# A change to a kernel

A Trainium2 kernel in Tile. Each change is traced through the code before it is run; then its result is given, and at the end why.

## The inputs

From the reference program:

~~~python
D_MODEL = 2048
BATCH = 1
SEQ = 512
DEPTH = 1
GRID_W = 64
MIX_WIDTH = D_MODEL
MLA_HEADS = 8
MLA_NOPE = 128
MLA_ROPE = 64
MLA_V = 128
MLA_Q_RANK = 512
MLA_KV_RANK = 256
ROPE_THETA = 10000.0
NA_HEADS = 8
NA_HEAD_DIM = 128
NA_ROWS_MAX = 8
NA_COLS = 16
D_FF = 4 * D_MODEL
Q_BLOCK = 128
NORM_EPS = 1e-6
MLA_WIDTH = MLA_HEADS * MLA_V
NA_WIDTH = NA_HEADS * NA_HEAD_DIM
MLA_QK = MLA_NOPE + MLA_ROPE
IN_COLS = MLA_Q_RANK + MLA_KV_RANK + MLA_ROPE + 3 * NA_WIDTH
kernel_name = "hybrid_mla_natten_sqrelu_block"
_drawn_inputs = setup_inputs
def setup_inputs(seed: int = 0) -> dict:
    key = jax.random.key(seed)
    ks = jax.random.split(key, 20)
    f32 = jnp.float32
    def nrm(k, shape, scale):
        return jax.random.normal(k, shape, f32) * scale
    def gain(k, n):
        return 1.0 + 0.02 * jax.random.normal(k, (DEPTH, n), f32)
    return {
        "x": jax.random.normal(ks[0], (BATCH, SEQ, D_MODEL), f32),
        "attn_norm_g": gain(ks[1], D_MODEL),
        "w_in": nrm(ks[2], (DEPTH, D_MODEL, IN_COLS), D_MODEL ** -0.5),
        "q_norm_g": gain(ks[3], MLA_Q_RANK),
        "w_uq": nrm(ks[4], (DEPTH, MLA_Q_RANK, MLA_HEADS * MLA_QK), MLA_Q_RANK ** -0.5),
        "kv_norm_g": gain(ks[5], MLA_KV_RANK),
        "w_ukv": nrm(ks[6], (DEPTH, MLA_KV_RANK, MLA_HEADS * (MLA_NOPE + MLA_V)), MLA_KV_RANK ** -0.5),
        "na_rpb": nrm(ks[7], (DEPTH, NA_HEADS, 2 * NA_ROWS_MAX - 1, 2 * NA_COLS - 1), 0.5),
        "mla_out_norm_g": gain(ks[8], MLA_WIDTH),
        "na_out_norm_g": gain(ks[9], NA_WIDTH),
        "w_out": nrm(ks[10], (DEPTH, MIX_WIDTH, D_MODEL), MIX_WIDTH ** -0.5),
        "mlp_norm_g": gain(ks[11], D_MODEL),
        "w_ff1": nrm(ks[12], (DEPTH, D_MODEL, D_FF), D_MODEL ** -0.5),
        "w_ff2": nrm(ks[13], (DEPTH, D_FF, D_MODEL), (1.5 * D_FF) ** -0.5),
        "final_norm_g": 1.0 + 0.02 * jax.random.normal(ks[14], (D_MODEL,), f32),
    }
def setup_inputs(seed=0):
    import zlib
    import numpy as np
    out = dict(_drawn_inputs(seed))
    spreads = {}
    factors = {'q_norm_g': 5.861,
     'kv_norm_g': 3.314,
     'mla_out_norm_g': 5.713,
     'na_out_norm_g': 5.424,
     'mlp_norm_g': 4.31,
     'final_norm_g': 2.8}
    for name, (base, spread) in spreads.items():
        noise = np.random.default_rng([zlib.crc32(name.encode()), seed]).standard_normal(out[name].shape)
        drawn = base * np.exp(spread * noise) if base else spread * noise
        out[name] = __import__('jax').numpy.asarray(drawn.astype(out[name].dtype))
    for name, factor in factors.items():
        out[name] = (out[name] * factor).astype(out[name].dtype)
    return out
~~~

## The kernel

This version passes the check below. Parts that the changes do not touch are left out, as marked.

~~~python
from contextlib import ExitStack
import numpy as np
import concourse.bass as bass
import concourse.tile as tile
from concourse import mybir
from concourse.masks import make_identity
from concourse._compat import with_exitstack
F32 = mybir.dt.float32
F32R = mybir.dt.float32r
AF = mybir.ActivationFunctionType
ALU = mybir.AluOpType
AX = mybir.AxisListType
PSUM = bass.MemoryType.PSUM
P = 128
D = 2048
S = 512
NM = S // P
DFF = 8192
QR, KVR, RP = 512, 256, 64
NCC = QR + KVR + RP
H = 8
QK = 192
EPS = 1e-6
MLA_SCALE = QK ** -0.5
NA_SCALE = 128 ** -0.5
UNIT = 1024
CH = [512] + [1024] * 7 + [512]
NSP = 3
G_MLP, G_Q, G_KV, G_A, G_N, G_IN, G_END = 0, 16, 20, 22, 30, 38, 54
@with_exitstack
def block_kernel(ctx, tc, x, xT, w_c, w_ckv, w_qkv, w_uqn, w_uqr, w_ukv, rpb, gcols, w_out, w_ff1, w_ff2, w_ff2s, g_fin,
                 cs, mask, out):
    nc = tc.nc
    KD = D // P
    stacks = {}
    def open_pool(name, bufs=1, **kw):
        e = ExitStack()
        p = e.enter_context(tc.tile_pool(name=name, bufs=bufs, **kw))
        stacks[name] = e
        return p
    def close_pool(name):
        stacks.pop(name).close()
    const = open_pool("const", side="left")
# ... lines 44 to 46 left out
    def mmt(name):
        return ps_mm.tile([P, 512], F32, name=name, tag="mm", bufs=4)
    def sct(name):
        return ps_ax.tile([P, 512], F32, name=name, tag="sc", bufs=2)
# ... lines 51 to 54 left out
    def raw_unit(src, name):
        n = src.shape[-1]
        raw = wp.tile([P, UNIT], F32, name=name + "r", tag="raw", bufs=3)
        nc.sync.dma_start(out=raw[:, :n], in_=src)
        return raw[:, :n]
    def unit_bufs(name):
        return [wp.tile([P, UNIT], F32R, name=f"{name}{t}", tag=t, bufs=4) for t in ("hi", "lo")]
    def unit(src, k, name):
        raw = raw_unit(src, name)
        n = src.shape[-1]
        u = [t[:, :n] for t in unit_bufs(name)]
        split(u[0], u[1], raw)
        return [t.rearrange("p (k n) -> p k n", k=k) for t in u]
    def split(hi, lo, src, scale=None):
        if scale is None:
            nc.scalar.copy(hi, src)
            nc.vector.tensor_tensor(out=lo, in0=src, in1=hi.bitcast(F32), op=ALU.subtract)
        else:
            nc.scalar.activation(hi, src, AF.Copy, scale=scale)
            nc.vector.scalar_tensor_tensor(out=lo, in0=src, scalar=scale, in1=hi.bitcast(F32),
                                           op0=ALU.mult, op1=ALU.subtract)
    def mm3(ps, a, b, first, last):
        (ah, al), (bh, bl) = a, b
        nc.tensor.matmul(ps, ah, bh, start=first, stop=False)
        nc.tensor.matmul(ps, ah, bl, start=False, stop=False)
        nc.tensor.matmul(ps, al, bh, start=False, stop=last)
    def scaled_copy(i, dst, src, scale):
        if i % 2 == 0:
# ... lines 83 to 88 stand in the diff
    nc.gpsimd.memset(nhalf, -0.5)
    ones = const.tile([P, P], F32, name="ones")
    nc.gpsimd.memset(ones, 1.0)
# ... lines 92 to 216 stand in the diff
    bvar = (0, 1, 1, 2)
# ... lines 218 to 260 stand in the diff
            st = na.tile([P, 3], F32, name=f"nst{h}_{i}", tag="nst", bufs=6)
            nc.vector.tensor_reduce(out=st[:, 0:1], in_=pd, axis=AX.X, op=ALU.max, negate=True)
            nc.scalar.activation(pd, pd, AF.Exp, bias=st[:, 0:1], scale=1.0, accum_out=st[:, 1:2])
            nc.vector.reciprocal(out=st[:, 2:3], in_=st[:, 1:2])
            nc.vector.tensor_scalar(out=pd, in0=pd, scalar1=st[:, 2:3], scalar2=None, op0=ALU.mult)
            tp = trt(f"nt{h}_{i}")
# ... lines 267 to 281 stand in the diff
        else:
            nc.scalar.activation(sq, po, AF.Square)
            nc.gpsimd.tensor_tensor(out=ss, in0=ss, in1=sq, op=ALU.add)
        nc.scalar.dma_start(out=dst[h * P:(h + 1) * P, :], in_=og)
    def token_rstd(ss, col, name):
        t = trt(name)
        for m in range(NM):
# ... lines 289 to 346 stand in the diff
        return uq, unit(w_ukv[0, p], 2, f"wk{p}")
    def mla_qk(h, uq, u):
        h2 = h % 2
        pq = mmt(f"mq{h}")
        for k in range(4):
            mm3(pq, pair(uq, k, slice(h2 * P, (h2 + 1) * P)), tuple(c[:, k] for c in cq), k == 0, k == 3)
        qq = [att.tile([P, S], F32R, name=f"mqs{h}_{j}", tag=f"mq{j}", bufs=2) for j in range(2)]
        split(qq[0], qq[1], pq)
        pk = mmt(f"mk{h}")
        for k in range(2):
            mm3(pk, pair(u, k, slice(h2 * 256, h2 * 256 + 128)), tuple(c[:, k] for c in ckv), k == 0, k == 1)
        kk = [att.tile([P, S], F32R, name=f"mks{h}_{j}", tag=f"mk{j}", bufs=2) for j in range(2)]
        split(kk[0], kk[1], pk)
        return qq, kk
    def mla_v(p, u):
        v = [att.tile([P, NM, 256], F32R, name=f"mv{p}_{j}", tag=f"mv{j}", bufs=2) for j in range(2)]
        for m in range(NM):
            pv_ = mmt(f"mvp{p}_{m}")
# ... lines 365 to 369 left out
    def mla_attn(p, h2, q, k, v):
        h = 2 * p + h2
        po = pvt(f"mo{h}")
        for half in range(2):
            pT = [att.tile([P, NM, 256], F32R, name=f"mpt{h}_{half}_{j}", tag=f"mpt{j}", bufs=2) for j in range(2)]
            for qh in range(2):
# ... lines 376 to 381 left out
                st = att.tile([P, 4], F32, name=f"mst{h}_{i}", tag="mst", bufs=6)
                nc.vector.reduce_max(out=st[:, 0:1], in_=sp, axis=AX.X)
                nc.vector.tensor_scalar(out=st[:, 1:2], in0=st[:, 0:1], scalar1=-MLA_SCALE, scalar2=None, op0=ALU.mult)
                pb = att.tile([P, S], F32, name=f"mp{h}_{i}", tag="mp", bufs=3)
# ... lines 386 to 393 left out
            for b in range(NM):
                mm3(po[:, half * 256:(half + 1) * 256], tuple(t[:, b, h2 * P:(h2 + 1) * P] for t in v),
                    tuple(t[:, b] for t in pT), b == 0, b == NM - 1)
        finish_head(att, po, h, G_A, ssa, a_d, "a")
    wts, vs, qks = {}, {}, {}
    def mla_proj(h):
        p = h // 2
        if h % 2 == 0:
            wts[p] = mla_weights(p)
        qks[h] = mla_qk(h, *wts[p])
        if h % 2 == 0:
            vs[p] = mla_v(p, wts[p][1])
    mla_proj(0)
# ... lines 407 to 415 stand in the diff
        return [iop.tile([P, UNIT], F32R, name=f"{name}_{j}", tag=f"io{j}", bufs=4) for j in range(2)]
    def load_T(src, i, name):
        t = [v.rearrange("p (k n) -> p k n", k=2) for v in iot(f"{name}{i}")]
        raw = wp.tile([P, UNIT], F32, name=f"{name}{i}r", tag="raw", bufs=3)
        rv = raw.rearrange("p (k n) -> p k n", k=2)
        nc.sync.dma_start(out=rv, in_=src.rearrange("(h p) n -> p h n", p=P)[:, 2 * i:2 * i + 2, :])
        split(t[0], t[1], rv)
        return t
    def out_half(aT, koff, n, evac, after=None, before=None):
        ps = [mmt(f"wo{koff}_{n}_{m}") for m in range(NM)]
# ... lines 426 to 438 left out
    X = []
# ... lines 440 to 443 left out
    def swap_pools():
# ... lines 445 to 448 left out
        X.extend([xpool.tile([P, 512], F32, name=f"X{n}_{m}") for m in range(NM)] for n in range(4))
# ... lines 450 to 453 left out
        def ev(m, ps, n=n):
# ... lines 455 to 457 left out
    ops1 = open_pool("ops1", side="right")
    hrp = open_pool("hrp", side="right")
    hr = hrp.tile([P, 8, S], F32, name="hr")
    hs_ = [hrp.tile([P, S], F32, name=f"hs{m}") for m in range(NM)]
    x_d = [tc.dram_tile([S, 512], F32, name=f"x_d{n}") for n in range(4)]
    ssx = const.tile([P, NM, 4], F32, name="ssx")
    ST = 48
    A = {k: [None, None] for k in ("a11", "a12", "a22", "s1", "s2", "s3", "s4")}
    def opt(pool, nm, g):
        if pool is iop:
            A[nm][g] = [v.rearrange("p (k n) -> p k n", k=4) for v in iot(f"{nm}_{g}")]
# ... lines 469 to 476 stand in the diff
        lo_, hi_ = hr[:, 4 * g:4 * g + 4, :256], hr[:, 4 * g:4 * g + 4, 256:]
        if n < 2:
            for j in range(4):
                nc.scalar.activation(hr[:, 4 * g + j], t[j], AF.Copy, scale=gks[j])
            o = opt(pools, "a11", g)
            split(o[0], o[1], lo_)
            TT(lo_, lo_, hi_, ALU.subtract)
            o = opt(pools, "s3", g)
            split(o[0], o[1], lo_)
            return None
        o = opt(pools, "a12", g)
# ... lines 488 to 504 left out
        def rest(pool):
            o = opt(pool, "a22", g)
            for j in range(4):
                split(o[0][:, j], o[1][:, j], t[j][:, 256:], gks[j])
        return rest
    for n in range(4):
        def ev(m, ps, n=n):
# ... lines 512 to 534 left out
        if n == 3:
            close_pool("xpool")
            rk = open_pool("rk", side="left")
        rest = mix(n, t, *((ops1, ops1) if n < 3 else (iop, rk)))
        if n == 2:
            rest(ops1)
        for m in range(NM):
            jk = hs[m]
# ... lines 543 to 545 left out
    rest(vp)
    R2 = 32
    es = stat[:, ST + 8:ST + 8 + NM]
    nc.vector.reciprocal(out=es, in_=stat[:, ST:ST + NM])
    nc.vector.tensor_scalar(out=es, in0=es, scalar1=EPS, scalar2=None, op0=ALU.mult)
    nc.vector.reduce_sum(out=stat[:, R2:R2 + NM], in_=ssx, axis=AX.X)
    nc.vector.scalar_tensor_tensor(out=stat[:, R2:R2 + NM], in0=stat[:, R2:R2 + NM], scalar=1.0 / D, in1=es, op0=ALU.mult, op1=ALU.add)
    nc.vector.reciprocal(out=stat[:, R2:R2 + NM], in_=stat[:, R2:R2 + NM])
    NC_ = len(CH)
    home = [(c, q) for c in range(NC_) for q in range(CH[c] // 256)]
    f_d = [[tc.dram_tile([P, UNIT], F32, name=f"f_d{c}_{q}") for q in range(CH[c] // 256)] for c in range(NC_)]
# ... lines 557 to 570 stand in the diff
        if i == 0:
            return first[kh]
# ... lines 573 to 613 stand in the diff
            nc.scalar.activation(v[h], v[h], AF.Square)
        c, q = home[i]
        nc.scalar.dma_start(out=f_d[c][q], in_=vt)
        if strassen(c):
            a11, a21, a12, a22 = (vt[:, j * 256:(j + 1) * 256] for j in range(4))
            st = sb(vp, "sv", i, UNIT, 2)
            s1, s2, s3, s4 = (st[:, j * 256:(j + 1) * 256] for j in range(4))
            TT(s1, a21, a22, ALU.add)
            TT(s3, a11, a21, ALU.subtract)
            TT(s2, s1, a11, ALU.subtract)
# ... lines 624 to 630 stand in the diff
    fpool = open_pool("fpool", side="left")
    fsp = open_pool("fsp", side="left")
    sfp = open_pool("sfp", side="right")
    SF = [sfp.tile([P, 8, 2, 256], F32, name=f"SF{th}") for th in range(2)]
    def sf(m, n):
        return SF[m // 2][:, 2 * n:2 * n + 2, m % 2, :]
    F, SS = {}, {}
    def load_f(c, q):
        if q == 0:
# ... lines 640 to 645 left out
        if c == 0:
            raw = raw_unit(f_d[c][q], name)
        else:
            raw = fsp.tile([P, UNIT], F32, name=name + "r", tag="fr", bufs=2)
# ... lines 650 to 652 left out
    def load_s(c, q):
        if q == 0:
            SS[c] = []
        raw = fsp.tile([P, UNIT], F32, name=f"sr{c}_{q}", tag="fr", bufs=2)
# ... lines 657 to 672 left out
        ps = [f2t(f"f2_{c}_{n}_{m}") for m in range(NM)]
# ... lines 674 to 686 left out
    BLK = {"a11": 0, "a21": 1, "a12": 2, "a22": 3, "s1": 0, "s2": 1, "s3": 2, "s4": 3}
    def sprod(ps, c, a, b, first):
        kw = dict(skip_group_check=True)
        src = (F if a[0] == "a" else SS)[c]
        for mm in range(2):
# ... lines 692 to 701 left out
        nm = f"{c}_{j}"
# ... lines 703 to 714 left out
        b11, b21, b12, b22 = ld(0, 0), ld(1, 0), ld(0, 1), ld(1, 1)
        PX, PY, PZ = (half(f2t(f"s{x}{nm}")) for x in "xyz")
        t2 = fsp.tile([P, UNIT], F32, name=f"st2_{nm}", tag="st2", bufs=1)
# ... lines 718 to 743 left out
    for c in range(NC_ - 1):
        nf = [(load_f, c + 1, q) for q in range(CH[c + 1] // 256)]
        ns_ = [(load_s, c + 1, q) for q in range(4)] if strassen(c + 1) else []
        def pop(lst):
            if lst:
                f, *a = lst.pop(0)
                f(*a)
        todo = nf + ns_
        if strassen(c):
# ... lines 753 to 760 stand in the diff
        while todo:
            pop(todo)
        k0 += CH[c]
    close_pool("fsp")
    lpool = open_pool("lpool", side="left")
    gF = lpool.tile([P, D], F32, name="gF")
    nc.scalar.dma_start(out=gF, in_=g_fin.partition_broadcast(P))
    us = {}
    for n in range(4):
        for g in range(2):
            src = w_ff2[k0 // 256 + g, n]
            if n == 1:
                raw = raw_unit(src, f"wl{n}_{g}")
# ... lines 774 to 780 left out
            raw = raw_unit(src, f"wl{n}_{g}")
# ... lines 782 to 784 left out
    RF = 36
# ... lines 786 to 797 left out
        jk = lpool.tile([P, S], F32, name=f"fj{m}", tag="fj", bufs=1)
# ... lines 799 to 811 left out
        nc.vector.reduce_sum(out=r, in_=ssx[:, m], axis=AX.X)
# ... lines 813 to 823 left out
def _constants():
# ... lines 825 to 831 left out
    mask = np.zeros((P, 3, 256), np.float32)
    ql = np.arange(P)[:, None] // 8
    j = np.arange(256)[None, :] // 8
    for v, (col, kcol) in enumerate(((ql, j - 8), (16 + ql, 8 + j), (48 + ql, 40 + j))):
        st = np.clip(col - 8, 0, 48)
# ... lines 837 to 839 left out
def kernel(**inputs):
# ... lines 841 to 846 left out
    rp = np.zeros((H, 47, 15), np.float32)
    rp[:, 8:39, :] = rpb.transpose(0, 2, 1)
    cs, mask = _constants()
    xp = a["x"].reshape(8, 64, D).transpose(1, 0, 2).reshape(S, D)
    gcols = np.concatenate([cols(a[n][0]) for n in ("mlp_norm_g", "q_norm_g", "kv_norm_g", "mla_out_norm_g", "na_out_norm_g", "attn_norm_g")], axis=1)
    def pack(w, k, n):
        kk, nn = w.shape
        return w.reshape(kk // (k * P), k, P, nn // n, n).transpose(0, 3, 2, 1, 4).reshape(kk // (k * P), nn // n, P, k * n)
    w2, r0 = [], 0
    for ch in CH:
        w2.append(a["w_ff2"][0][r0:r0 + ch].reshape(ch // 256, 2, P, D).transpose(1, 0, 2, 3).reshape(ch, D))
# ... lines 858 to 866 stand in the diff
        "w_ff2": pack(w2, 2, 512), "w_ff2s": pack(w2[512:DFF - 512, :NSP * 512], 4, 256), "g_fin": a["final_norm_g"], "cs": cs, "mask": mask,
    }
    nc = bacc.Bacc("TRN2", target_bir_lowering=False, num_devices=1)
    arrays, args = {}, []
    for name, v in feeds.items():
        v = np.ascontiguousarray(v)
        arrays[f"in_{name}_dram"] = v
        args.append(nc.dram_tensor(f"in_{name}_dram", v.shape, mybir.dt.from_np(v.dtype), kind="ExternalInput").ap())
    args.append(nc.dram_tensor("out_0_dram", (S, D), F32, kind="ExternalOutput").ap())
# ... lines 876 to 880 left out
~~~

## The check

Each version is built for the chip and then run in the instruction-level simulator with its race detector on. The run must end, and the outputs must be finite and agree with the reference within bounds. A version can fail by a data race, a semaphore race, a deadlock, NaN or inf, wrong values, a read of memory that it has not written, or a refusal by the build. The simulator fills memory that was never written with NaN and refuses most reads of bytes that still belong to an earlier tile. Tile gives a tile its slot at its first write; tiles of one tag take their slots in the order in which the code first writes them, while other ready work may be reordered; a deadlock over slots is found when the kernel is built. The race detector takes semaphore waits and drains, with what follows from them, as order. Queue order serves between TensorE's matmuls and transposes, except in the row-tile case below; on another engine it does not order a compute instruction's write after an earlier compute instruction's read, whatever the distance. It also counts as data races, when nothing orders them, two engines on one PSUM bank and 32-partition quadrant, reads included; two matmuls from different row tiles of one tiling mode into one bank and quadrant; and two Pool instructions in which different Q7 cores both read or both write the same 16 partitions, the cores being counted from each operand's start partition. A wait on an engine's compute instruction covers its earlier compute instructions. Most reads of SBUF or PSUM bytes last written under another tensor's name are refused, padding included.

## Change 1, to the kernel above

~~~diff
--- before.py
+++ after.py
@@ -83,6 +83,8 @@
             nc.scalar.activation(dst, src, AF.Copy, scale=scale)
         else:
             nc.vector.tensor_scalar(out=dst, in0=src, scalar1=scale, scalar2=None, op0=ALU.mult)
+    def pair(u, k, cs_):
+        return tuple(t[:, k, cs_] for t in u)
     ident = const.tile([P, P], F32, name="ident")
     make_identity(nc, ident)
     nhalf = const.tile([P, 4], F32, name="nhalf")
@@ -92,125 +94,224 @@
     gc = const.tile([P, G_END], F32, name="gc")
     nc.scalar.dma_start(out=gc, in_=gcols)
     css = const.tile([P, 2, NM, RP // 2], F32, name="css")
-    stat = const.tile([P, 64], F32, name="stat")
+    stat = const.tile([P, 96], F32, name="stat")
     def rstd(dst, ss, n, cnt):
         nc.vector.tensor_scalar(out=dst, in0=ss, scalar1=1.0 / n, scalar2=EPS, op0=ALU.mult, op1=ALU.add)
         nc.gpsimd.tensor_tensor(out=dst, in0=dst, in1=nhalf[:, :cnt], op=ALU.pow)
     HR = RP // 2
-    qsp = open_pool("qsp", side="right")
-    cqp = open_pool("cqp", side="left")
-    cq = [cqp.tile([P, 4, S], F32R, name=f"cq{j}") for j in range(2)]
-    qst = [qsp.tile([P, S], F32R, name=f"qst{h}") for h in range(H)]
-    ckn = cqp.tile([P, NM, KVR + RP], F32, name="ckn")
-    krd = cqp.tile([P, NM, 2, RP], F32, name="krd")
-    rB = cqp.tile([P, S], F32, name="rB")
+    KH = KD // 2
+    SQ_, RQ_, SX, RX, SP, SS_ = 8, 12, 40, 4, 64, 68
     hpool = open_pool("hpool", side="right")
-    hT = [[hpool.tile([P, 2, S], F32R, name=f"hT{g}_{j}") for j in range(2)] for g in range(KD // 2)]
-    def hTk(k, ms):
-        return tuple(t[:, k % 2, ms] for t in hT[k // 2])
-    def pair(u, k, cs_):
-        return tuple(t[:, k, cs_] for t in u)
-    xT_v = xT.rearrange("(k p) t -> p k t", p=P)
-    SX, RX, SQ_, RQ_ = 40, 4, 8, 12
-    ln = open_pool("ln", side="right")
+    AT = [[hpool.tile([P, 3, 256], F32R, name=f"AT{k}_{j}") for j in range(2)] for k in range(KH)]
+    AS = [[hpool.tile([P, 4, 256], F32R, name=f"AS{k}_{j}") for j in range(2)] for k in range(KH)]
+    lat = open_pool("lat", side="left")
+    cn = lat.tile([P, NM, QR], F32, name="cn")
+    ckn = lat.tile([P, NM, KVR + RP], F32, name="ckn")
+    krd = lat.tile([P, NM, 2, RP], F32, name="krd")
+    jk = lat.tile([P, QR], F32, name="jk")
+    ln = open_pool("ln", side="left")
+    def square_sum(i, dst, src, junk):
+        nc.scalar.activation(junk, src, AF.Square, accum_out=dst)
+    def spread(name, col, ps):
+        for m in range(NM):
+            dg = ln.tile([P, P], F32, name=f"{name}{m}", tag="dg", bufs=2)
+            nc.vector.tensor_scalar(out=dg, in0=ident, scalar1=stat[:, col + m:col + m + 1], scalar2=None, op0=ALU.mult)
+            nc.tensor.matmul(ps[:, m * P:(m + 1) * P], ones, dg, start=True, stop=True)
+    xv = x.rearrange("(m p) n -> p m n", p=P)
+    xc = ln.tile([P, NM, 256], F32, name="xc", tag="xn", bufs=2)
+    nc.sync.dma_start(out=xc, in_=xv[:, :, :256])
+    rB = ln.tile([P, 4, 256], F32, name="rB")
+    for m in range(NM):
+        square_sum(m, stat[:, SP + m:SP + m + 1], xc[:, m], xc[:, m])
+    rstd(stat[:, SS_:SS_ + NM], stat[:, SP:SP + NM], 256, NM)
+    rt_ = mmt("rbt")
+    spread("dg", SS_, rt_)
+    rt2 = rt_.rearrange("p (h n) -> p h n", h=2)
+    nc.vector.tensor_copy(out=rB[:, 1:3], in_=rt2[:, 0:1].broadcast_to([P, 2, 256]))
+    nc.vector.tensor_copy(out=rB[:, 0:4:3], in_=rt2[:, 1:2].broadcast_to([P, 2, 256]))
     pcs = [mmt(f"pc{m}") for m in range(NM)]
-    for g in range(KD // 2):
-        xt = ln.tile([P, 2, S], F32, name=f"xt{g}", tag="xt", bufs=3)
-        nc.sync.dma_start(out=xt, in_=xT_v[:, 2 * g:2 * g + 2])
-        u = unit(w_c[g, 0], 2, f"wc{g}")
+    pks = [(sct, sct, trt, pvt)[m](f"pk{m}")[:, :KVR + RP] for m in range(NM)]
+    def TT(out, a, b, op):
+        nc.vector.tensor_tensor(out=out, in0=a, in1=b, op=op)
+    def sums(k, xt):
+        a21, a11, a12, a22 = (xt[:, b] for b in range(4))
+        TT(a22, a21, a22, ALU.add)
+        TT(a21, a11, a21, ALU.subtract)
+        TT(a11, a22, a11, ALU.subtract)
+        TT(a12, a12, a11, ALU.subtract)
+        split(AS[k][0], AS[k][1], xt)
+    pend = None
+    for k in range(KH):
+        xt = ln.tile([P, 4, 256], F32, name=f"xt{k}", tag="xt", bufs=4)
+        nc.sync.dma_start(out=xt, in_=xT[k].rearrange("p (b n) -> p b n", b=4))
+        u = unit(w_c[k, 0], 2, f"wc{k}")
+        u2 = unit(w_ckv[k, 0], 2, f"wk{k}")
         for j in range(2):
-            k = 2 * g + j
-            split(hT[g][0][:, j], hT[g][1][:, j], xt[:, j], gc[:, G_IN + k:G_IN + k + 1])
+            nc.vector.scalar_tensor_tensor(out=xt[:, 2 * j:2 * j + 2], in0=xt[:, 2 * j:2 * j + 2],
+                                           scalar=gc[:, G_IN + k + KH * j:G_IN + k + KH * j + 1],
+                                           in1=rB[:, 2 * j:2 * j + 2], op0=ALU.mult, op1=ALU.mult)
+        a21 = [ln.tile([P, 256], F32R, name=f"a21_{k}_{j}", tag=f"a21{j}", bufs=2) for j in range(2)]
+        split(AT[k][0], AT[k][1], xt[:, 1:4])
+        split(a21[0], a21[1], xt[:, 0])
+        if pend is not None:
+            sums(*pend)
+        pend = (k, xt)
+        xn = ln.tile([P, 1024], F32, name=f"xn{k}", tag="xn", bufs=2)
+        nc.sync.dma_start(out=xn, in_=x[(k // 2) * P:(k // 2 + 1) * P, (k % 2) * 1024:(k % 2 + 1) * 1024])
+        square_sum(k, stat[:, SX + k:SX + k + 1], xn, xn)
         for j in range(2):
-            k = 2 * g + j
             for m in range(NM):
-                mm3(pcs[m], hTk(k, slice(m * P, (m + 1) * P)), pair(u, j, slice(0, QR)), k == 0, k == KD - 1)
+                ms = slice(m % 2 * P, (m % 2 + 1) * P)
+                if j == 0 and m > 1:
+                    a = tuple(t[:, ms] for t in a21)
+                else:
+                    a = tuple(t[:, (m // 2 + 1 if j else 0), ms] for t in AT[k])
+                st, sp_ = k == 0 and j == 0, k == KH - 1 and j == 1
+                mm3(pcs[m], a, pair(u, j, slice(0, QR)), st, sp_)
+                mm3(pks[m], a, pair(u2, j, slice(0, KVR + RP)), st, sp_)
+    sums(*pend)
     nc.scalar.dma_start(out=css, in_=cs)
+    nc.vector.reduce_sum(out=stat[:, RX:RX + NM], in_=stat[:, SX:SX + 2 * NM].rearrange("p (m j) -> p m j", j=2), axis=AX.X)
+    r_ = stat[:, RX:RX + NM]
+    nc.vector.tensor_scalar(out=r_, in0=r_, scalar1=1.0 / D, scalar2=EPS, op0=ALU.mult, op1=ALU.add)
+    TT(r_, r_, stat[:, SS_:SS_ + NM], ALU.mult)
+    TT(r_, r_, stat[:, SS_:SS_ + NM], ALU.mult)
+    nc.gpsimd.tensor_tensor(out=r_, in0=r_, in1=nhalf[:, :NM], op=ALU.pow)
     for m in range(NM):
-        for j in range(2):
-            xn = ln.tile([P, 1024], F32, name=f"xn{m}_{j}", tag="xn", bufs=2)
-            nc.sync.dma_start(out=xn, in_=x[m * P:(m + 1) * P, j * 1024:(j + 1) * 1024])
-            nc.scalar.activation(xn, xn, AF.Square, accum_out=stat[:, SX + 2 * m + j:SX + 2 * m + j + 1])
-    nc.vector.reduce_sum(out=stat[:, RX:RX + NM], in_=stat[:, SX:SX + 2 * NM].rearrange("p (m j) -> p m j", j=2), axis=AX.X)
-    rstd(stat[:, RX:RX + NM], stat[:, RX:RX + NM], D, NM)
-    cns = []
+        scaled_copy(m, cn[:, m], pcs[m], stat[:, RX + m:RX + m + 1])
     for m in range(NM):
-        cn = ln.tile([P, QR], F32, name=f"cn{m}")
-        scaled_copy(m, cn, pcs[m], stat[:, RX + m:RX + m + 1])
-        cns.append(cn)
-    for m, cn in enumerate(cns):
-        jk = ln.tile([P, QR], F32, name=f"jq{m}", tag="jq", bufs=1)
-        nc.scalar.activation(jk, cn, AF.Square, accum_out=stat[:, SQ_ + m:SQ_ + m + 1])
-    rstd(stat[:, RQ_:RQ_ + NM], stat[:, SQ_:SQ_ + NM], QR, NM)
-    for m, cn in enumerate(cns):
-        nc.vector.tensor_scalar(out=cn, in0=cn, scalar1=stat[:, RQ_ + m:RQ_ + m + 1], scalar2=None, op0=ALU.mult)
-    for k in range(4):
-        t = (trt, sct, pvt, sct)[k](f"ct{k}")
-        for m, cn in enumerate(cns):
-            nc.tensor.transpose(t[:, m * P:(m + 1) * P], cn[:, k * P:(k + 1) * P], ident)
-        split(cq[0][:, k], cq[1][:, k], t, gc[:, G_Q + k:G_Q + k + 1])
-    rt_ = sct("rbt")
-    for m in range(NM):
-        dg = ln.tile([P, P], F32, name=f"dg{m}", tag="dg", bufs=2)
-        nc.vector.tensor_scalar(out=dg, in0=ident, scalar1=stat[:, RX + m:RX + m + 1], scalar2=None, op0=ALU.mult)
-        nc.tensor.matmul(rt_[:, m * P:(m + 1) * P], ones, dg, start=True, stop=True)
-    nc.vector.tensor_copy(out=rB, in_=rt_)
-    urs = []
-    for g in range(2):
-        raw = raw_unit(w_uqr[g, 0], f"wr{g}")
-        hi, lo = unit_bufs(f"wr{g}")
-        split(hi, lo, raw)
-        urs.append((hi, lo))
-    pr = []
-    for m in range(NM):
-        pt = sct(f"pr{m}")
-        for k in range(4):
-            mm3(pt, tuple(c[:, k, m * P:(m + 1) * P] for c in cq),
-                tuple(t[:, (k % 2) * 512:(k % 2 + 1) * 512] for t in urs[k // 2]), k == 0, k == 3)
-        pr.append(pt)
-    qrn = ln.tile([P, NM, H, 2, 2, HR], F32, name="qrn")
-    for m in range(NM):
-        pv_ = pr[m].rearrange("p (h d r) -> p h d r", h=H, d=2)
-        cb = css[:, 0, m].unsqueeze(1).broadcast_to([P, H, HR])
-        sb = css[:, 1, m].unsqueeze(1).broadcast_to([P, H, HR])
-        tt = [ln.tile([P, H, HR], F32, name=f"rt{m}_{j}", tag=f"rt{j}", bufs=1) for j in range(4)]
-        for j, (d, f) in enumerate(((0, cb), (1, sb), (0, sb), (1, cb))):
-            nc.vector.tensor_tensor(out=tt[j], in0=pv_[:, :, d], in1=f, op=ALU.mult)
-        nc.vector.tensor_tensor(out=qrn[:, m, :, 0, 0], in0=tt[0], in1=tt[1], op=ALU.subtract)
-        nc.vector.tensor_tensor(out=qrn[:, m, :, 0, 1], in0=tt[2], in1=tt[3], op=ALU.add)
-        nc.scalar.copy(qrn[:, m, :, 1], qrn[:, m, :, 0])
-    for h in range(H):
-        t = (pvt, trt)[h % 2](f"qt{h}")
-        for m in range(NM):
-            nc.tensor.transpose(t[:, m * P:(m + 1) * P],
-                                qrn[:, m, h].rearrange("p e d r -> p (e d r)"), ident)
-        nc.scalar.copy(qst[h], t)
-        lo = qst[h][RP:]
-        nc.vector.tensor_tensor(out=lo, in0=t[RP:], in1=lo.bitcast(F32), op=ALU.subtract)
+        scaled_copy(m + 1, ckn[:, m], pks[m], stat[:, RX + m:RX + m + 1])
+    rt_ = mmt("rhot")
+    spread("dh", RX, rt_)
     close_pool("ln")
     n_d = tc.dram_tile([P * H, S], F32, name="n_d")
     a_d = tc.dram_tile([P * H, S], F32, name="a_d")
     g_d = tc.dram_tile([8, H, 47, 8], F32, name="g_d")
     b_d = tc.dram_tile([P, H, 256], F32, name="b_d")
+    cq_d = tc.dram_tile([P, NM, QR], F32, name="cq_d")
+    ckv_d = tc.dram_tile([P, NM, KVR], F32, name="ckv_d")
+    kr_d = tc.dram_tile([P, NM, 2 * RP], F32, name="kr_d")
+    q_d, k_d, v_d = ([tc.dram_tile([P, 1024], F32, name=f"{t}_d{p}") for p in range(4)] for t in "qkv")
     for qr in range(8):
         nc.gpsimd.dma_start(out=g_d[qr], in_=rpb[:, :, 7 - qr:15 - qr])
     for ql in range(16):
         nc.gpsimd.dma_start(out=b_d[ql * 8:(ql + 1) * 8],
                             in_=g_d[:, :, 15 - ql:47 - ql, :].rearrange("q h c r -> q h (c r)"))
-    na = open_pool("na", side="right")
-    msk = na.tile([P, 3, 256], F32, name="msk")
-    nc.scalar.dma_start(out=msk, in_=mask)
+    def opB(nm, src):
+        u = unit_bufs(nm)
+        split(u[0], u[1], src)
+        return [t.rearrange("p (k n) -> p k n", k=8) for t in u]
+    def strassen_t(nm, getA, b, m1, tile, v, t2, mid=None):
+        def prod(ps, a, bop, first):
+            for kk in range(8):
+                ah, al = getA(a, kk)
+                bh, bl = (t[:, kk] for t in bop)
+                kw = dict(skip_group_check=True)
+                nc.tensor.matmul(ps, bh, ah, start=first and kk == 0, stop=False, **kw)
+                nc.tensor.matmul(ps, bh, al, start=False, stop=False, **kw)
+                nc.tensor.matmul(ps, bl, ah, start=False, stop=kk == 7, **kw)
+        b11, b21, b12, b22 = b
+        PX, PY, PZ = mmt(f"px{nm}")[:, :256], mmt(f"py{nm}")[:, :256], mmt(f"pz{nm}")[:, :256]
+        prod(PX, "a11", opB(f"ob11{nm}", b11), True)
+        u2, z5 = tile("u2", 256), tile("z5", 256)
+        nc.scalar.copy(m1, PX)
+        prod(PY, "a12", opB(f"ob21{nm}", b21), True)
+        if mid is not None:
+            mid()
+        TT(b11, b12, b11, ALU.subtract)
+        TT(t2, b22, b11, ALU.subtract)
+        prod(PX, "s2", opB(f"ot2{nm}", t2), False)
+        TT(v[0][:, :256], PY, m1, ALU.add)
+        nc.scalar.copy(u2, PX)
+        prod(PZ, "s1", opB(f"ot1{nm}", b11), True)
+        nc.scalar.copy(z5, PZ)
+        TT(b12, b22, b12, ALU.subtract)
+        prod(PX, "s3", opB(f"ot3{nm}", b12), False)
+        TT(v[1][:, 256:], PX, z5, ALU.add)
+        prod(PZ, "s4", opB(f"ob22{nm}", b22), False)
+        TT(v[1][:, :256], PZ, u2, ALU.add)
+        TT(t2, b21, t2, ALU.subtract)
+        prod(PX, "a22", opB(f"ot4{nm}", t2), False)
+        return PX
+    nap = open_pool("nap", side="right")
+    rho = nap.tile([P, S], F32, name="rho")
+    nc.vector.tensor_copy(out=rho, in_=rt_)
+    HA = {"a11": (0, AT), "a12": (1, AT), "a22": (2, AT), "s3": (0, AS), "s2": (1, AS), "s4": (2, AS), "s1": (3, AS)}
+    def getH(a, kk):
+        b, t = HA[a]
+        return tuple(w[:, b] for w in t[kk])
+    def latents():
+        for m in range(NM):
+            nc.scalar.activation(jk, cn[:, m], AF.Square, accum_out=stat[:, SQ_ + m:SQ_ + m + 1])
+        rstd(stat[:, RQ_:RQ_ + NM], stat[:, SQ_:SQ_ + NM], QR, NM)
+        for m in range(NM):
+            nc.scalar.activation(cn[:, m], cn[:, m], AF.Copy, scale=stat[:, RQ_ + m:RQ_ + m + 1])
+        for m in range(NM):
+            nc.scalar.activation(jk[:, :KVR], ckn[:, m, :KVR], AF.Square, accum_out=stat[:, 16 + m:17 + m])
+        rstd(stat[:, 20:24], stat[:, 16:20], KVR, NM)
+        for m in range(NM):
+            c = ckn[:, m, :KVR]
+            nc.scalar.activation(c, c, AF.Copy, scale=stat[:, 20 + m:21 + m])
+        kt_ = jk.rearrange("p (j m r) -> p j m r", j=4, m=NM)
+        x1, x2 = ckn[:, :, KVR:KVR + HR], ckn[:, :, KVR + HR:]
+        for j, (a, f) in enumerate(((x1, css[:, 0]), (x2, css[:, 1]), (x1, css[:, 1]), (x2, css[:, 0]))):
+            nc.vector.tensor_tensor(out=kt_[:, j], in0=a, in1=f, op=ALU.mult)
+        nc.vector.tensor_tensor(out=krd[:, :, 0, :HR], in0=kt_[:, 0], in1=kt_[:, 1], op=ALU.subtract)
+        nc.vector.tensor_tensor(out=krd[:, :, 0, HR:], in0=kt_[:, 2], in1=kt_[:, 3], op=ALU.add)
+        nc.scalar.copy(krd[:, :, 1], krd[:, :, 0])
+        nc.sync.dma_start(out=cq_d, in_=cn)
+        nc.sync.dma_start(out=ckv_d, in_=ckn[:, :, :KVR])
+        nc.sync.dma_start(out=kr_d, in_=krd.rearrange("p m d r -> p m (d r)"))
+    def na_proj(which, p, mid):
+        i = which * 4 + p
+        nm = f"_{which}{p}"
+        b = []
+        for nh in range(2):
+            for kh in range(2):
+                src = w_qkv[kh, 2 * i + nh]
+                if nh == 0:
+                    b.append(raw_unit(src, f"nb{kh}{nm}"))
+                else:
+                    t = nap.tile([P, UNIT], F32, name=f"nb{kh}1{nm}", tag="b1", bufs=2)
+                    nc.sync.dma_start(out=t, in_=src)
+                    b.append(t)
+        def tile(t, w):
+            return nap.tile([P, w], F32, name=f"n{t}{nm}", tag=t, bufs=1)
+        vt = nap.tile([P, 1024], F32, name=f"nv{nm}", tag="v", bufs=2)
+        v = [vt[:, h * 512:(h + 1) * 512] for h in range(2)]
+        PX = strassen_t(nm, getH, b, tile("m1", 256), tile, v, tile("t2", UNIT), mid)
+        if which < 2:
+            nc.scalar.copy(v[0][:, 256:], PX)
+            vv = vt.rearrange("p (h n) -> p h n", h=2)
+            TT(vv, vv, rho.unsqueeze(1).broadcast_to([P, 2, S]), ALU.mult)
+            nc.scalar.dma_start(out=(q_d, k_d)[which][p], in_=vt)
+            return None
+        nc.scalar.copy(v[0][:, 256:], PX)
+        def rest():
+            vn = nap.tile([P, NM, 256], F32, name=f"vn{p}", tag="v", bufs=2)
+            for g in range(2):
+                t = sct(f"vt{p}_{g}").rearrange("p (m h d) -> p m h d", m=2, h=2)
+                for mm in range(2):
+                    m = 2 * g + mm
+                    for h in range(2):
+                        nc.tensor.transpose(t[:, mm, h], v[h][:, m * P:(m + 1) * P], ident)
+                for mm in range(2):
+                    m = 2 * g + mm
+                    nc.scalar.activation(vn[:, m].rearrange("p (h d) -> p h d", h=2), t[:, mm], AF.Copy,
+                                         scale=stat[:, RX + m:RX + m + 1])
+            nc.scalar.dma_start(out=v_d[p], in_=vn.rearrange("p m d -> p (m d)"))
+        return rest
+    vT = [na_proj(2, 0, None)]
+    latents()
+    close_pool("lat")
+    na = open_pool("na", side="left")
     ssn = na.tile([P, S], F32, name="ssn")
-    pbs = []
-    for b in range(2):
-        widths = (256, 384, 384, 256)
-        pb = [na.tile([P, w], F32, name=f"pb{b}_{i}") for i, w in enumerate(widths)]
-        nc.gpsimd.memset(pb[0][:, 192:], 0.0)
-        nc.gpsimd.memset(pb[3][:, :64], 0.0)
-        for i in (1, 2):
-            nc.gpsimd.memset(pb[i][:, :64], 0.0)
-            nc.gpsimd.memset(pb[i][:, 320:], 0.0)
-        pbs.append(pb)
+    pbs = [na.tile([P, w], F32, name=f"pb{i}") for i, w in enumerate((256, 384, 384, 256))]
+    nc.gpsimd.memset(pbs[0][:, 192:], 0.0)
+    nc.gpsimd.memset(pbs[3][:, :64], 0.0)
+    for i in (1, 2):
+        nc.gpsimd.memset(pbs[i][:, :64], 0.0)
+        nc.gpsimd.memset(pbs[i][:, 320:], 0.0)
     doff = (0, 64, 64, 64)
     k0s = (0, 64, 192, 320)
     nks = (192, 256, 256, 192)
@@ -218,43 +319,24 @@
     boff = (64, 0, 0, 0)
     blk0 = (0, 0, 1, 2)
     nblk = (2, 3, 3, 2)
-    def na_proj(p):
-        vn = na.tile([P, NM, 256], F32, name=f"vn{p}", tag="vn", bufs=2)
-        qs, ks_ = [], []
-        for which, lst in ((0, qs), (1, ks_)):
-            pq = [mmt(f"nq{p}_{which}_{h}") for h in range(2)]
-            for g in range(4):
-                u = unit(w_qkv[g, which * 4 + p], 4, f"wq{p}_{which}_{g}")
-                for j in range(4):
-                    k = 4 * g + j
-                    for h in range(2):
-                        mm3(pq[h], pair(u, j, slice(h * P, (h + 1) * P)), hTk(k, slice(0, S)), k == 0, k == KD - 1)
-            for h in range(2):
-                t = na.tile([P, S], F32, name=f"qk{p}_{which}_{h}", tag=f"qk{which}", bufs=4)
-                nc.vector.tensor_tensor(out=t, in0=pq[h], in1=rB, op=ALU.mult)
-                lst.append(t)
-        pvs = [mmt(f"nv{p}_{m}") for m in range(NM)]
-        for g in range(4):
-            u = unit(w_qkv[g, 8 + p], 4, f"wv{p}_{g}")
-            for j in range(4):
-                k = 4 * g + j
-                for m in range(NM):
-                    mm3(pvs[m][:, :256], hTk(k, slice(m * P, (m + 1) * P)), pair(u, j, slice(0, 256)), k == 0, k == KD - 1)
-        for m in range(NM):
-            nc.scalar.activation(vn[:, m, :], pvs[m][:, :256], AF.Copy, scale=stat[:, RX + m:RX + m + 1])
-        return vn, qs, ks_
-    def na_attn(p, h2, vn, qT, kT):
-        h = 2 * p + h2
-        bt = na.tile([P, 256], F32, name=f"bt{h}", tag="bt", bufs=2)
+    def na_attn(h):
+        p, h2 = h // 2, h % 2
+        qT, kT = (na.tile([P, S], F32, name=f"n{t}{h}", tag=f"n{t}", bufs=1) for t in "qk")
+        vn = na.tile([P, NM, P], F32, name=f"nvn{h}", tag="nv", bufs=1)
+        nc.sync.dma_start(out=qT, in_=q_d[p][:, h2 * S:(h2 + 1) * S])
+        nc.sync.dma_start(out=kT, in_=k_d[p][:, h2 * S:(h2 + 1) * S])
+        nc.sync.dma_start(out=vn, in_=v_d[p].rearrange("p (m d) -> p m d", m=NM)[:, :, h2 * P:(h2 + 1) * P])
+        bt = na.tile([P, 256], F32, name=f"bt{h}", tag="bt", bufs=1)
         nc.sync.dma_start(out=bt, in_=b_d[:, h, :])
         bm = na.tile([P, 3, 256], F32, name=f"bm{h}", tag="bm", bufs=1)
-        nc.gpsimd.tensor_tensor(out=bm, in0=msk, in1=bt.unsqueeze(1).broadcast_to([P, 3, 256]), op=ALU.add)
+        nc.sync.dma_start(out=bm, in_=mask)
+        nc.gpsimd.tensor_tensor(out=bm, in0=bm, in1=bt.unsqueeze(1).broadcast_to([P, 3, 256]), op=ALU.add)
         po = pvt(f"no{h}")
         for i in range(4):
             nk, k0 = nks[i], k0s[i]
             sp = sct(f"ns{h}_{i}")
             nc.tensor.matmul(sp[:, :nk], qT[:, i * P:(i + 1) * P], kT[:, k0:k0 + nk], start=True, stop=True)
-            pb = pbs[h % 2][i]
+            pb = pbs[i]
             pd = pb[:, doff[i]:doff[i] + nk]
             nc.vector.scalar_tensor_tensor(out=pd, in0=sp[:, :nk], scalar=NA_SCALE,
                                            in1=bm[:, bvar[i], boff[i]:boff[i] + nk], op0=ALU.mult, op1=ALU.add)
@@ -267,15 +349,15 @@
             nb = nblk[i]
             for b in range(nb):
                 nc.tensor.transpose(tp[:, b * P:(b + 1) * P], pb[:, b * P:(b + 1) * P], ident)
-            pT = na.tile([P, 384], F32, name=f"npt{h}_{i}", tag="npt", bufs=3)
+            pT = na.tile([P, 384], F32, name=f"npt{h}_{i}", tag="npt", bufs=2)
             nc.scalar.copy(pT[:, :nb * P], tp[:, :nb * P])
             for b in range(nb):
-                nc.tensor.matmul(po[:, i * P:(i + 1) * P], vn[:, blk0[i] + b, h2 * P:(h2 + 1) * P],
+                nc.tensor.matmul(po[:, i * P:(i + 1) * P], vn[:, blk0[i] + b],
                                  pT[:, b * P:(b + 1) * P], start=(b == 0), stop=(b == nb - 1))
-        finish_head(na, po, h, G_N, ssn, n_d, "n")
-    def finish_head(pool, po, h, goff, ss, dst, tag):
+        finish_head(na, po, h, G_N, ssn, n_d, "n", 1)
+    def finish_head(pool, po, h, goff, ss, dst, tag, bufs=2):
         sq = pool.tile([P, S], F32, name=f"{tag}sq{h}", tag="fsq", bufs=1)
-        og = pool.tile([P, S], F32, name=f"{tag}og{h}", tag="fog", bufs=2)
+        og = pool.tile([P, S], F32, name=f"{tag}og{h}", tag="fog", bufs=bufs)
         nc.scalar.activation(og, po, AF.Copy, scale=gc[:, goff + h:goff + h + 1])
         if h == 0:
             nc.scalar.activation(ss, po, AF.Square)
@@ -289,58 +371,85 @@
             nc.tensor.matmul(t[:, m:m + 1], ss[:, m * P:(m + 1) * P], ones[:, :1], start=True, stop=True)
         nc.vector.tensor_scalar(out=stat[:, col:col + NM], in0=t[:, :NM], scalar1=1.0 / (H * P), scalar2=EPS, op0=ALU.mult, op1=ALU.add)
         nc.gpsimd.tensor_tensor(out=stat[:, col:col + NM], in0=stat[:, col:col + NM], in1=nhalf[:, :NM], op=ALU.pow)
-    prev = None
+    RN, RA, R2, RF = 24, 28, 32, 36
+    mid = vT[0]
     for p in range(4):
-        cur = na_proj(p)
-        if prev is not None:
+        for which in (2, 0, 1):
+            if (p, which) != (0, 2):
+                mid = na_proj(which, p, mid)
+        if p > 0:
             for h2 in range(2):
-                na_attn(p - 1, h2, prev[0], prev[1][h2], prev[2][h2])
-        prev = cur
-    for h2 in range(2):
-        na_attn(3, h2, prev[0], prev[1][h2], prev[2][h2])
-    RN, RA, R2, RF = 24, 28, 32, 36
-    token_rstd(ssn, RN, "rn")
-    close_pool("na")
-    pcs = [mmt(f"pk{m}") for m in range(NM)]
-    for g in range(KD // 2):
-        u = unit(w_ckv[g, 0], 2, f"wck{g}")
-        for j in range(2):
-            k = 2 * g + j
-            for m in range(NM):
-                mm3(pcs[m][:, :KVR + RP], hTk(k, slice(m * P, (m + 1) * P)), pair(u, j, slice(0, KVR + RP)),
-                    k == 0, k == KD - 1)
+                na_attn(2 * p - 2 + h2)
+    close_pool("nap")
     close_pool("hpool")
-    att = open_pool("att", side="right")
-    prj = open_pool("prj", side="right")
-    ckv = [prj.tile([P, 2, S], F32R, name=f"ckv{j}") for j in range(2)]
-    krh = att.tile([P, S], F32R, name="krh")
-    krl = att.tile([RP, S], F32R, name="krl")
+    qsp = open_pool("qsp", side="right")
+    qst = [qsp.tile([P, S], F32R, name=f"qst{h}") for h in range(H)]
+    krh = qsp.tile([P, S], F32R, name="krh")
+    krl = qsp.tile([RP, S], F32R, name="krl")
+    cq = [qsp.tile([P, 4, S], F32R, name=f"cq{j}") for j in range(2)]
+    ckv = [qsp.tile([P, 2, S], F32R, name=f"ckv{j}") for j in range(2)]
+    ln = open_pool("ln", side="right")
+    cn = ln.tile([P, NM, QR], F32, name="cnl")
+    ckn = ln.tile([P, NM, KVR], F32, name="cknl")
+    krs = ln.tile([P, NM, 2 * RP], F32, name="krs")
+    nc.sync.dma_start(out=cn, in_=cq_d)
+    nc.sync.dma_start(out=ckn, in_=ckv_d)
+    nc.sync.dma_start(out=krs, in_=kr_d)
+    for k in range(4):
+        t = (trt, pvt)[k % 2](f"ct{k}")
+        for m in range(NM):
+            nc.tensor.transpose(t[:, m * P:(m + 1) * P], cn[:, m, k * P:(k + 1) * P], ident)
+        split(cq[0][:, k], cq[1][:, k], t, gc[:, G_Q + k:G_Q + k + 1])
+    urs = []
+    for g in range(2):
+        raw = raw_unit(w_uqr[g, 0], f"wr{g}")
+        hi, lo = unit_bufs(f"wr{g}")
+        split(hi, lo, raw)
+        urs.append((hi, lo))
+    pr = []
     for m in range(NM):
-        scaled_copy(m, ckn[:, m], pcs[m][:, :KVR + RP], stat[:, RX + m:RX + m + 1])
-    for m in range(NM):
-        jk = prj.tile([P, KVR], F32, name=f"jkv{m}", tag="jkv", bufs=1)
-        nc.scalar.activation(jk, ckn[:, m, :KVR], AF.Square, accum_out=stat[:, 16 + m:17 + m])
-    rstd(stat[:, 20:24], stat[:, 16:20], KVR, NM)
-    for m in range(NM):
-        c = ckn[:, m, :KVR]
-        nc.vector.tensor_scalar(out=c, in0=c, scalar1=stat[:, 20 + m:21 + m], scalar2=None, op0=ALU.mult)
-    kt_ = prj.tile([P, 4, NM, HR], F32, name="kt_")
-    x1, x2 = ckn[:, :, KVR:KVR + HR], ckn[:, :, KVR + HR:]
-    for j, (a, f) in enumerate(((x1, css[:, 0]), (x2, css[:, 1]), (x1, css[:, 1]), (x2, css[:, 0]))):
-        nc.vector.tensor_tensor(out=kt_[:, j], in0=a, in1=f, op=ALU.mult)
-    nc.vector.tensor_tensor(out=krd[:, :, 0, :HR], in0=kt_[:, 0], in1=kt_[:, 1], op=ALU.subtract)
-    nc.vector.tensor_tensor(out=krd[:, :, 0, HR:], in0=kt_[:, 2], in1=kt_[:, 3], op=ALU.add)
-    nc.scalar.copy(krd[:, :, 1], krd[:, :, 0])
+        pt = (mmt, sct)[m % 2](f"pr{m}")
+        for k in range(4):
+            mm3(pt, tuple(c[:, k, m * P:(m + 1) * P] for c in cq),
+                tuple(t[:, (k % 2) * 512:(k % 2 + 1) * 512] for t in urs[k // 2]), k == 0, k == 3)
+        pr.append(pt)
     for k in range(2):
-        t = sct(f"kt{k}")
+        t = (trt, pvt)[k](f"kt{k}")
         for m in range(NM):
             nc.tensor.transpose(t[:, m * P:(m + 1) * P], ckn[:, m, k * P:(k + 1) * P], ident)
         split(ckv[0][:, k], ckv[1][:, k], t, gc[:, G_KV + k:G_KV + k + 1])
     t = trt("krt")
     for m in range(NM):
-        nc.tensor.transpose(t[:, m * P:(m + 1) * P], krd[:, m].rearrange("p d r -> p (d r)"), ident)
+        nc.tensor.transpose(t[:, m * P:(m + 1) * P], krs[:, m], ident)
     nc.scalar.copy(krh, t)
     nc.vector.tensor_tensor(out=krl, in0=t[:RP], in1=krh[:RP].bitcast(F32), op=ALU.subtract)
+    qrn = ln.tile([P, NM, H, 2, 2, HR], F32, name="qrn")
+    for m in range(NM):
+        pv_ = pr[m].rearrange("p (h d r) -> p h d r", h=H, d=2)
+        cb = css[:, 0, m].unsqueeze(1).broadcast_to([P, H, HR])
+        sb_ = css[:, 1, m].unsqueeze(1).broadcast_to([P, H, HR])
+        tt = [ln.tile([P, H, HR], F32, name=f"rt{m}_{j}", tag=f"rt{j}", bufs=1) for j in range(4)]
+        for j, (d, f) in enumerate(((0, cb), (1, sb_), (0, sb_), (1, cb))):
+            nc.vector.tensor_tensor(out=tt[j], in0=pv_[:, :, d], in1=f, op=ALU.mult)
+        nc.vector.tensor_tensor(out=qrn[:, m, :, 0, 0], in0=tt[0], in1=tt[1], op=ALU.subtract)
+        nc.vector.tensor_tensor(out=qrn[:, m, :, 0, 1], in0=tt[2], in1=tt[3], op=ALU.add)
+        nc.scalar.copy(qrn[:, m, :, 1], qrn[:, m, :, 0])
+    def rope_T():
+        for h in range(H):
+            t = (pvt, trt)[h % 2](f"qt{h}")
+            for m in range(NM):
+                nc.tensor.transpose(t[:, m * P:(m + 1) * P],
+                                    qrn[:, m, h].rearrange("p e d r -> p (e d r)"), ident)
+            nc.scalar.copy(qst[h], t)
+            lo = qst[h][RP:]
+            nc.vector.tensor_tensor(out=lo, in0=t[RP:], in1=lo.bitcast(F32), op=ALU.subtract)
+    na_attn(6)
+    rope_T()
+    close_pool("ln")
+    na_attn(7)
+    token_rstd(ssn, RN, "rn")
+    close_pool("na")
+    att = open_pool("att", side="right")
     ssa = att.tile([P, S], F32, name="ssa")
     def mla_weights(p):
         uq = unit(w_uqn[0, p], 4, f"wq{p}")
@@ -407,9 +516,6 @@
     for h in range(H):
         if h + 1 < H:
             mla_proj(h + 1)
-        else:
-            close_pool("prj")
-            close_pool("cqp")
         mla_attn(h // 2, h % 2, *qks[h], vs[h // 2])
     iop = open_pool("iop", side="left")
     def iot(name):
@@ -469,8 +575,6 @@
         else:
             A[nm][g] = [pool.tile([P, 4, 256], F32R, name=f"{nm}_{g}_{j}") for j in range(2)]
         return A[nm][g]
-    def TT(out, a, b, op):
-        nc.vector.tensor_tensor(out=out, in0=a, in1=b, op=op)
     def mix(n, t, pools, pool4):
         g = n % 2
         gks = [gc[:, G_MLP + 4 * n + j:G_MLP + 4 * n + j + 1] for j in range(4)]
@@ -557,14 +661,6 @@
     s_d = [[tc.dram_tile([P, UNIT], F32, name=f"s_d{c}_{q}") for q in range(CH[c] // 256)] for c in range(NC_)]
     def strassen(c):
         return 0 < c < NC_ - 1
-    def prod(ps, a, b, first):
-        for kk in range(8):
-            ah, al = (t[:, kk % 4] for t in A[a][kk // 4])
-            bh, bl = (t[:, kk] for t in b)
-            kw = dict(skip_group_check=True)
-            nc.tensor.matmul(ps, bh, ah, start=first and kk == 0, stop=False, **kw)
-            nc.tensor.matmul(ps, bh, al, start=False, stop=False, **kw)
-            nc.tensor.matmul(ps, bl, ah, start=False, stop=kk == 7, **kw)
     def blk(i, kh, nh):
         if nh == 0:
             return raw_unit(w_ff1[kh, 2 * i], f"b{kh}0_{i}")
@@ -573,41 +669,16 @@
         b = rk.tile([P, UNIT], F32, name=f"b{kh}1_{i}", tag=f"b{kh}1", bufs=2)
         nc.sync.dma_start(out=b, in_=w_ff1[kh, 2 * i + 1])
         return b
-    def opB(nm, src):
-        u = unit_bufs(nm)
-        split(u[0], u[1], src)
-        return [t.rearrange("p (k n) -> p k n", k=8) for t in u]
     def sb(pool, nm, i, w, bufs):
         return pool.tile([P, w], F32, name=f"{nm}_{i}", tag=nm, bufs=bufs)
-    def pair_a(i):
-        b11 = blk(i, 0, 0)
-        PX = mmt(f"px{i}")[:, :256]
-        prod(PX, "a11", opB(f"ob11_{i}", b11), True)
-        m1 = sb(rk, "m1", i, 256, 1)
-        return b11, PX, m1
-    def pair_b(i, b11, PX, m1):
-        b21, b12, b22 = blk(i, 1, 0), blk(i, 0, 1), blk(i, 1, 1)
-        PY, PZ = mmt(f"py{i}")[:, :256], sct(f"pz{i}")[:, :256]
-        u2, z5 = sb(rk, "u2", i, 256, 1), sb(rk, "z5", i, 256, 1)
+    def getA(a, kk):
+        return tuple(t[:, kk % 4] for t in A[a][kk // 4])
+    def ff1_pair(i):
+        b = [blk(i, kh, nh) for nh in range(2) for kh in range(2)]
         vt = sb(vp, "v", i, UNIT, 2)
         v = [vt[:, h * 512:(h + 1) * 512] for h in range(2)]
         t2 = sb(rk, "t2", i, UNIT, 1) if i else wp.tile([P, UNIT], F32, name="t2_0", tag="raw", bufs=3)
-        nc.scalar.copy(m1, PX)
-        prod(PY, "a12", opB(f"ob21_{i}", b21), True)
-        TT(b11, b12, b11, ALU.subtract)
-        TT(t2, b22, b11, ALU.subtract)
-        prod(PX, "s2", opB(f"ot2_{i}", t2), False)
-        TT(v[0][:, :256], PY, m1, ALU.add)
-        nc.scalar.copy(u2, PX)
-        prod(PZ, "s1", opB(f"ot1_{i}", b11), True)
-        nc.scalar.copy(z5, PZ)
-        TT(b12, b22, b12, ALU.subtract)
-        prod(PX, "s3", opB(f"ot3_{i}", b12), False)
-        TT(v[1][:, 256:], PX, z5, ALU.add)
-        prod(PZ, "s4", opB(f"ob22_{i}", b22), False)
-        TT(v[1][:, :256], PZ, u2, ALU.add)
-        TT(t2, b21, t2, ALU.subtract)
-        prod(PX, "a22", opB(f"ot4_{i}", t2), False)
+        PX = strassen_t(f"_{i}", getA, b, sb(rk, "m1", i, 256, 1), lambda t, w: sb(rk, t, i, w, 1), v, t2)
         nc.scalar.activation(v[0][:, 256:], PX, AF.Relu)
         for h in (1, 0):
             nc.scalar.activation(v[h], v[h], AF.Relu)
@@ -624,7 +695,7 @@
             TT(s4, a12, s2, ALU.subtract)
             nc.sync.dma_start(out=s_d[c][q], in_=st)
     for i in range(DFF // 256):
-        pair_b(i, *pair_a(i))
+        ff1_pair(i)
     close_pool("rk")
     close_pool("vp")
     close_pool("ops1")
@@ -753,8 +824,7 @@
             for j in range(NSP):
                 spair(c, j, no_hook)
         def late():
-            pop(todo)
-            if strassen(c):
+            for _ in range(2):
                 pop(todo)
         for n in range(NSP if strassen(c) else 0, 4):
             plain(c, n, k0, late)
@@ -858,9 +928,12 @@
         r0 += ch
     w2 = np.concatenate(w2)
     w_in, w_uq = a["w_in"][0], a["w_uq"][0].reshape(QR, H, QK)
+    kperm = np.arange(D).reshape(2, D // 256, P).transpose(1, 0, 2).reshape(-1)
+    xh = xp.T.reshape(2, D // 256, P, S)
+    xh = np.concatenate([xh[0][:, :, S // 2:], xh[0][:, :, :S // 2], xh[1]], axis=2)
     feeds = {
-        "x": xp, "xT": xp.T,
-        "w_c": pack(w_in[:, :QR], 2, QR), "w_ckv": pack(w_in[:, QR:NCC], 2, KVR + RP), "w_qkv": pack(w_in[:, NCC:], 4, 256),
+        "x": xp, "xT": xh,
+        "w_c": pack(w_in[kperm, :QR], 2, QR), "w_ckv": pack(w_in[kperm, QR:NCC], 2, KVR + RP), "w_qkv": pack(w_in[:, NCC:], 8, P),
         "w_uqn": pack(w_uq[:, :, :P].reshape(QR, H * P), 4, 256), "w_uqr": pack(w_uq[:, :, P:].reshape(QR, H * RP), 2, 512),
         "w_ukv": pack(a["w_ukv"][0], 2, 512),
         "rpb": rp, "gcols": gcols, "w_out": pack(a["w_out"][0], 2, 512), "w_ff1": pack(a["w_ff1"][0], 8, P),
~~~

### Trace

1. Hunks in order.
- `pair` moves up, and `stat` grows to 96 columns.
- Phase one is rewritten: `hpool` (right) holds `AT` and `AS`, and `lat` and `ln` are on the left. There are new `xc`, `rB`, `pks`, `sums`, and `cq_d`, `ckv_d`, `kr_d`, `q_d`, `k_d`, `v_d` in DRAM.
- `strassen_t`, `nap`, `latents` and a new `na_proj` replace the direct projection.
- `na` becomes smaller, and `na_attn(h)` reloads q, k, v and the mask from DRAM. `finish_head` gets `bufs`.
- The head loop is reordered. `qsp` and a second `ln` rebuild `cq`, `ckv`, `krh`, `krl`, `qst`.
- The closes of `prj` and `cqp` go, and `TT` moves up.
- The ff1 pair uses `strassen_t` with PZ in tag `mm`.
- `late` pops twice.
- Host feeds `xT`, `w_c`, `w_ckv`, `w_qkv` are repacked.

2. Does the token/contraction layout agree? The host builds blocks (K0, tokens 256..511), (K0, 0..255), (K1, 0..255), (K1, 256..511), giving shape (8, 128, 1024). So `xt[:, 0..3]` is a21, a11, a12, a22. `AT = xt[:, 1:4]`. With j=0, m=0 the code reads `AT[0]`=a11; with j=0, m=3 it reads `a21[:, 128:256]`; with j=1, m=3 it reads index 3//2+1=2, a22. `kperm` pairs chunk k with chunk k+8, and the gain column is `G_IN + k + KH * j`. Correct for k=0, 4 and 7.

3. Does the provisional scale cancel? `rB[:, 1:3]` takes tokens 0..255 and `rB[:, 0:4:3]` takes blocks 0 and 3. The activations carry s from the first 256 features. `r_` becomes (mean+eps)·s·s, then power -0.5, which is rstd/s. The product is the true rstd. `stat` columns 4..23, 40..47 and 64..71 do not overlap.

4. `sums` in place: a22:=a21+a22 (S1), a21:=a11-a21 (S3), a11:=S1-a11 (S2), a12:=a12-S2 (S4). `AS` order is S3, S2, S4, S1, and `HA` indexes 0, 1, 2, 3 the same way.

5. `strassen_t`: PX=P1. PY=P2, and v[0][:256] is P1+P2. t2=b22-T1, so PX becomes U2. PZ=P5. With T3, PX becomes U3, and v[1][256:]=U3+P5. PZ+=S4·B22, and v[1][:256] adds U2. The last operand is b21-t2, the negative of T4, giving U3-P4 in PX. All four quadrants match. The b list is kh inside nh, hence b11, b21, b12, b22, as it is unpacked. Only the first product into a bank has `start`. The Trainium skill's PSUM page says that a later matmul without it adds where the bits are set, and copies leave those bits alone.

6. PSUM slots: `mm` has 4. `rbt` takes one, `pc0..2` the others, and `pc3` follows the copies out of `rbt`. `pks` takes two `sc`, one `trt` and one `pvt`. Next pairs take PX, PY, PZ from the four `mm` slots, each freed by reads earlier in the code. No cycle.

7. Could tag `v`, two slots, lock up? The first writes are value vt (A), `vn` in `mid()` (B), and the query vt (A), whose first write `TT(v[0][:, :256], ...)` comes after `mid()`. A's readers are the transposes in `mid()`. Then key vt takes B after the `v_d` DMA. `mid` is None for p=0, which=1 and passes onward correctly for p=1..3. It resolves.

8. Tag `raw`, three slots: b11 stays until the split for `ot1` and b21 until the last operand, one is spare, and in ff1 i=0 `t2_0` takes the third. Nothing earlier in the order waits on a later one.

9. DRAM round trips: `q_d[p]` halves are heads, read back as `h2 * S`. `v_d` is written as (m d) with d=256 and read with slice `h2 * P`. `kr_d` holds 128 columns per m and `krs` matches. `kt_` uses 4·4·32=512 columns of `jk`. `bm` is loaded and then added in place on Pool, SBUF only. Operands are legal.

10. Space in phase one. All of const, wp, `hpool`, `lat` and `ln` are open together. Bytes per partition:
- wp: raw 3·4096, hi 4·4096, lo 4·4096 = 45056.
- hpool: AT 16·3072 = 49152, AS 16·4096 = 65536; together 114688.
- lat: cn 8192, ckn 5120, krd 2048, jk 2048 = 17408.
- ln: dg 1024, xn 8192, rB 4096, xt 4·4096 = 16384, a21 2 tags·2·1024 = 4096; together 33792.
- Subtotal 210944.
- const: ident 512, ones 512, css 1024, gc 216, stat 384, nhalf 16 = 2664 (ssx adds 64).
- Total 213608, or 213672 with ssx.

11. The limit: the Trainium skill's SBUF page gives 224 KiB active less 16 KiB of DMA-descriptor scratch, about 208 KiB, which is 212992 bytes. The total is over by 616 bytes, before padding and before any tile in lines left out. Can something not be live? `ln` closes only after `spread("dh", RX, rt_)`, `lat` after `latents()`, and `AS` is written inside the loop while `xt` is in use. All five coexist.

12. Compare other phases. The former attention phase: const 2600, wp 45056, qsp 16384, cqp 25600, hpool 65536, na about 56000, total about 211200, under the limit. The new attention phase: 47784 + 114688 + nap 25600 + na about 24700 = about 212800, also under, barely. Only the new first phase crosses 212992.

13. `late` now pops twice for chunk 0 too. The load order stays the same and the remainder is drained by `while todo`. The internals of `plain` are left out; nothing printed turns this into a fault.

14. Weighing: the arithmetic, layouts, slot order and DRAM names all close. The first-phase space total exceeds the stated usable SBUF by about 0.6 KiB. It would be met at build time on every schedule. The doubt is that the limit is stated only approximately. The forecast is a refusal by the build for lack of SBUF space when `ln` is placed. Should the real limit be slightly larger, the riskiest access is `vn` sharing tag `v`, closed by the late first write of the next vt.

Verdict before the run: the build refuses it (chance of passing: 36 in 100).

### Result

The version was refused by the build.

~~~text
ValueError: Not enough space for pool "ln" with 33 kb per partition, max_allocated=0 in MemoryType.SB. There was 32.15625 kb per partition left
  Pool allocated at kernel.py:38
  line 950, in kernel: block_kernel(tc, *args)
  line 893, in block_kernel: close_pool(name)
  line 42, in close_pool: stacks.pop(name).close()
~~~

## Trying a fix

Step 10 found this fault: its 33792 bytes for `ln` are the message's 33 kb. The 32.15625 kb left is 32928 bytes, so the shortfall is 864. Deducting `hpool` and `nap` leaves `na` 24736 bytes; with padded `nst` slots it needs 24768, contrary to step 12.

~~~diff
--- before.py
+++ after.py
@@ -95,5 +95,5 @@
     nc.scalar.dma_start(out=gc, in_=gcols)
     css = const.tile([P, 2, NM, RP // 2], F32, name="css")
-    stat = const.tile([P, 96], F32, name="stat")
+    stat = const.tile([P, 64], F32, name="stat")
     def rstd(dst, ss, n, cnt):
         nc.vector.tensor_scalar(out=dst, in0=ss, scalar1=1.0 / n, scalar2=EPS, op0=ALU.mult, op1=ALU.add)
@@ -101,5 +101,5 @@
     HR = RP // 2
     KH = KD // 2
-    SQ_, RQ_, SX, RX, SP, SS_ = 8, 12, 40, 4, 64, 68
+    SQ_, RQ_, SX, RX, SP, SS_ = 8, 12, 40, 4, 24, 28
     hpool = open_pool("hpool", side="right")
     AT = [[hpool.tile([P, 3, 256], F32R, name=f"AT{k}_{j}") for j in range(2)] for k in range(KH)]
@@ -143,5 +143,5 @@
     pend = None
     for k in range(KH):
-        xt = ln.tile([P, 4, 256], F32, name=f"xt{k}", tag="xt", bufs=4)
+        xt = ln.tile([P, 4, 256], F32, name=f"xt{k}", tag="xt", bufs=3)
         nc.sync.dma_start(out=xt, in_=xT[k].rearrange("p (b n) -> p b n", b=4))
         u = unit(w_c[k, 0], 2, f"wc{k}")
~~~

Three `xt` slots cut `ln` to 29696 bytes; only the current and pending tiles must coexist, so no slot cycle arises. Columns 24 to 31 are free until `RN` and `RA`, so `stat` returns to 64 columns and gives 128 bytes back to every phase. `na` then has 24864 bytes for 24768. The remaining risk is a fault hidden by this refusal, likely a pool total in left-out lines or the larger `qsp` beside `att`. Chance of passing: 80 in 100.

The patched version passed the check.

The run confirms that the patched version fits in every phase and computes right values; it was not run on a chip. The patch cures the fault for the check. It gives up one of four `xt` slots, so one tile less of load overlap. The `stat` hunk, meant for `na`, was never tested alone, so the 32-byte overflow is not proven. That columns 24 to 31 are free rests partly on left-out lines.

## Why change 1 failed

The deciding rule comes from the message: the pools open together, on both sides, must fit in SBUF, and a pool that does not fit in the remainder is refused when the kernel is built. Before the change `hpool` held only `hT`, 65536 bytes; now `AT` takes 49152 bytes and `AS` 65536, together 114688, and `hpool` stays open beside the first phase and the attention phase alike.

The same rule likely catches `na` too. It rests on 32-byte padding of each `nst` slot, and no run shows that second refusal.

On a chip. The build refuses this version, so no program exists and nothing reaches a chip.

The trace in hindsight. Steps 10 and 11 decided it: the five coexisting groups and the size of `ln` hold. The shortfall of 616 bytes was given "before padding and before any tile in lines left out", and the build's is larger.

Step 12 is likely false where it says of the new attention phase "also under, barely". With the message's remainder and 32-byte padding, `nap` plus `na` need 50368 bytes against 50336; this was not run alone. The patched version has 128 bytes more there.

Step 13 rested on the left-out body of `plain`. The refusal settles the doubt over the approximate limit, and the patched version's pass supports the arithmetic and layouts that it leaves unchanged.

To carry over. When a change adds resident tiles such as `AS` beside pools already near the SBUF limit, add up in bytes every phase's simultaneously open pools, with each slot rounded up to a multiple of 32 bytes. After one phase is found over, sum the other tight phases just as exactly.
